# Two-layer transformer trunk: four mixing branches, cross-attention, dense FFN, mixture of experts

A Trainium2 kernel in raw Bass, and a series of changes to it. Each change is traced through the code, then its result is given.

The kernel runs a list of steps, `PLAN`, on the tensor, scalar and vector engines, each with its own instruction block that walks the steps in turn. Large weights arrive as slabs in a four-slot `ring` with one `landed` semaphore per slot. Smaller mixing weights sit in `mw`, which the sync queue loads for the first layer and the scalar queue reloads for the second. Most working buffers are carved from one `arena` and the matmul results lie in eight PSUM banks. Named semaphores with thresholds scaled by layer, chunk or unit order the engines against each other, while `link` orders dependent instructions within the vector engine and within the scalar engine.

## The inputs

The reference program's inputs, by name, type and shape:

~~~text
x: float32 [1, 256, 1024]
mem: float32 [1, 256, 1024]
positions: int32 [1, 256]
norm_mix: float32 [2, 1024]
w_in: float32 [2, 1024, 2972]
nsa_cmp_pe: float32 [2, 2, 32, 64]
nsa_cmp_w1: float32 [2, 2, 32, 64, 128]
nsa_cmp_w2: float32 [2, 2, 128, 64]
pool_w: float32 [2, 4, 64, 64]
pool_scale: float32 [2, 256]
rwkv_mu: float32 [2, 896]
rwkv_w0: float32 [2, 256]
rwkv_w2: float32 [2, 32, 256]
rwkv_a0: float32 [2, 256]
rwkv_a2: float32 [2, 32, 256]
rwkv_g2: float32 [2, 64, 256]
rwkv_v0: float32 [1, 256]
rwkv_v1: float32 [1, 1024, 32]
rwkv_v2: float32 [1, 32, 256]
rwkv_k_k: float32 [2, 256]
rwkv_k_a: float32 [2, 256]
rwkv_r_k: float32 [2, 4, 64]
rwkv_ln: float32 [2, 256]
gla_a2: float32 [2, 16, 128]
gla_ab: float32 [2, 128]
gla_norm: float32 [2, 64]
w_gate: float32 [2, 4, 1024, 1024]
b_gate: float32 [2, 4, 1024]
w_branch: float32 [2, 4, 256, 1024]
w_out: float32 [2, 1024, 1024]
norm_ca: float32 [2, 1024]
mem_norm: float32 [1024]
w_ca_q: float32 [2, 1024, 256]
w_ca_kv: float32 [2, 1024, 512]
w_ca_o: float32 [2, 256, 1024]
norm_ffn: float32 [2, 1024]
ffn_w_gate: float32 [1, 1024, 2816]
ffn_w_up: float32 [1, 1024, 2816]
ffn_w_down: float32 [1, 2816, 1024]
moe_router: float32 [1, 1024, 8]
moe_w_gate: float32 [1, 8, 1024, 2816]
moe_w_up: float32 [1, 8, 1024, 2816]
moe_w_down: float32 [1, 8, 2816, 1024]
norm_final: float32 [1024]
~~~

## The kernel

This version passes the check below. Parts that the changes do not touch are left out, as marked.

~~~python
from contextlib import ExitStack
import numpy as np
import concourse.bass as bass
from concourse import mybir
F32 = mybir.dt.float32
I32 = mybir.dt.int32
U32 = mybir.dt.uint32
ALU = mybir.AluOpType
ACT = mybir.ActivationFunctionType
AX = mybir.AxisListType.X
P = 128
DEPTH, D, SEQ, MEM = 2, 1024, 256, 256
KC = D // P
TT = SEQ // P
HD = 64
W_BR = 256
N_BR = 4
DFF, N_EXP = 2816, 8
FC = DFF // P
EPS, GN_EPS = 1e-6, 64e-5
NEG = -1e30
CMP_LEN, CMP_STRIDE = 32, 16
N_CMP = (SEQ - CMP_LEN) // CMP_STRIDE + 1
ROPE_HALF = 8
C_RW = 64
C_GL = 16
N_GL = SEQ // C_GL
OCT = 8 * P
SLAB = 3 * OCT
RING = 4
N_TM = 4
N_FM = 4
O_CMP, O_MERGE, O_OUT, O_KV, O_CQ, O_CO = 0, 4, 44, 52, 56, 58
N_OCT = 60
LAYER_SLABS = N_TM + N_FM + N_OCT // 3
FIRST_SLAB = [0, LAYER_SLABS + FC]
N_SLABS = 2 * LAYER_SLABS + FC * (1 + N_EXP)
TM_Q, TM_KS, TM_KW, TM_KC, TM_VC, TM_VS, TM_VW, TM_POOL, TM_GV, TM_END = (
    0, 256, 384, 512, 640, 768, 896, 1024, 1280, 1536)
FM_R, FM_K, FM_V, FM_LR, FM_GQ, FM_GK, FM_OG, FM_MISC = 0, 2, 4, 6, 7, 8, 9, 11
MISC_V1, MISC_GATES = 32, 64
PAR_COLS = dict(norm_mix=8, norm_ca=8, norm_ffn=8, mem_norm=8, b_gate=32, pool_scale=2, mu=7, w0=2, a0=2,
                k_k=2, k_a=2, r_k=2, ln=2, v0=2, ab=1, gnorm=1, pe=32, router=64)
PAR = {}
for _n, _c in PAR_COLS.items():
    PAR[_n] = sum(PAR_COLS[m] for m in list(PAR_COLS)[:len(PAR)])
N_PAR = sum(PAR_COLS.values())
MIX_COLS = dict(w2=256, a2=256, g2=256, v2=256, gla_a2=128, pool=256, cmp=128)
MIX = {}
for _n, _c in MIX_COLS.items():
    MIX[_n] = sum(MIX_COLS[m] for m in list(MIX_COLS)[:len(MIX)])
N_MIX = sum(MIX_COLS.values())
CON_COLS = dict(ident=128, causal=512, cmp_add=2 * N_CMP, cmp_keep=2 * N_CMP, level=6 * 128, rw_b=256, rw_k=256,
                gl_causal=128, pool=4 * 384, reset64=512, reset16=256, ones=128, chunk16=8, freq=8, iota=8)
CON = {}
for _n, _c in CON_COLS.items():
    CON[_n] = sum(CON_COLS[m] for m in list(CON_COLS)[:len(CON)])
N_CON = sum(CON_COLS.values())
PLAN = [("norm", 0)]
# ... lines 60 to 64 left out
def slabs_of(plan):
    n = 0
    for step, l in plan:
        n = {"project": FIRST_SLAB[min(l, 1)] + N_TM + N_FM, "nsa": FIRST_SLAB[min(l, 1)] + 10,
             "merge": FIRST_SLAB[min(l, 1)] + 8 + 18,
             "memory": FIRST_SLAB[min(l, 1)] + 8 + 19, "cross": FIRST_SLAB[min(l, 1)] + 8 + 20,
             "ffn": FIRST_SLAB[1], "moe": N_SLABS}.get(step, n)
    return n
def trunk(nc, stream, params, mixw, consts, x_in, mem_in, pos_in, gain_in, out):
    n_slabs = slabs_of(PLAN)
    with ExitStack() as ctx:
        def sb(name, shape, dt=F32):
            return ctx.enter_context(nc.sbuf_tensor(name, shape, dt))
        def sem(name):
            return ctx.enter_context(nc.semaphore(name))
# ... lines 80 to 87 left out
        par = sb("par", [P, DEPTH, N_PAR])
        mw = sb("mw", [P, N_MIX])
        con = sb("con", [P, N_CON])
        pos = sb("pos", [P, 3], I32)
# ... lines 92 to 95 left out
        ps = ctx.enter_context(nc.psum_tensor("ps", [P, 8 * 512], F32))
        def bank(b, n=1):
            return ps[:, b * 512:(b + n) * 512]
        class Carve:
            def __init__(self, at=0):
                self.at = at
            def __call__(self, *shape):
                n = int(np.prod(shape))
                v = arena[:, self.at:self.at + n]
                self.at += n
                assert self.at <= 17000, self.at
                names = "abcde"[:len(shape)]
                if len(shape) == 1:
                    return v
                return v.rearrange("p (" + " ".join(names) + ") -> p " + " ".join(names),
                                   **dict(zip(names, shape)))
        def parc(l, name, i=0, n=1):
            c = PAR[name] + i
            return par[:, l, c:c + n]
        def conc(name, a=0, n=None):
            c = CON[name] + a
            return con[:, c:c + (CON_COLS[name] - a if n is None else n)]
        def mixc(name, a=0, n=128):
            return mw[:, MIX[name] + a:MIX[name] + a + n]
        def spread(ap, axis, n):
            v = ap.unsqueeze(axis)
            shape = list(v.shape)
            shape[axis] = n
            return v.broadcast_to(shape)
        ident = conc("ident")
        c = Carve()
# ... lines 127 to 169 left out
        rw_ep, rw_g, rw_bt, rw_kt, rw_rk, rw_bonus = (c(2, SEQ) for _ in range(6))
        rw_s = c(2, 2, HD)
        rw_lrx = c(SEQ)
        work = c.at
# ... lines 174 to 198 left out
        c = Carve()
        fin_gain = c(D)
        fin_x = c(TT, D)
        landed = [sem(f"slab_landed_{i}") for i in range(RING)]
        slab_read = sem("slab_read")
        loads = sem("loads")
        mix_loaded = sem("mix_loaded")
        gain_loaded = sem("gain_loaded")
        stored = sem("stored")
        dve_step = sem("dve_step")
# ... lines 209 to 288 left out
        def _(sp):
# ... lines 290 to 293 left out
            sp.dma_start(pos[:, :], pos_in).then_inc(loads, 16)
            sp.dma_start(mw[:, :], mixw[0]).then_inc(mix_loaded, 16)
            for n in range(min(RING, n_slabs)):
                sp.dma_start(ring[:, n, :], stream[n]).then_inc(landed[n], 16)
# ... lines 298 to 311 left out
        def _(pe):
            reading = {"slab": -1}
            def mm(o, a, b, start=True, stop=True):
                return pe.matmul(o, a, b, start=start, stop=stop, skip_group_check=True)
            def slab(n):
                if reading["slab"] != n:
                    pe.wait_ge(landed[n % RING], 16 * (n // RING + 1))
                    reading["slab"] = n
                    reading["release"] = n > 0
                return ring[:, n % RING, :]
            def octet(l, o):
                s = slab(FIRST_SLAB[l] + N_TM + N_FM + o // 3)
                return s[:, (o % 3) * OCT:(o % 3 + 1) * OCT]
            def first(ins):
                if reading.get("release"):
                    ins.then_inc(slab_read, 1)
                    reading["release"] = False
            def turn(o, i, n=P):
                return pe.transpose(o, i, conc("ident")[0:n, 0:n])
            def norm(k):
                for kc in range(KC):
# ... lines 333 to 374 left out
            def scores(u, tt, keys):
                nk = keys.shape[2]
                for hp in range(2):
                    for h2 in range(2):
                        h = 2 * h2 + hp if u % 6 < 4 else 2 * hp + h2
                        m = mm(bank(2 * (u % 2) + h // 2)[:, (h % 2) * 256:(h % 2) * 256 + nk],
                               qpad[:, hp, h2, tt * P:(tt + 1) * P], keys[:, hp, :])
                m.then_inc(scored, 1)
            def turn_probs(u, nk):
                pe.wait_ge(exped, u + 1)
                for h in range(4):
                    for kb in range(nk // P):
                        m = turn(bank(4, 2)[:, (2 * h + kb) * P:(2 * h + kb + 1) * P],
                                 prob[:, u % 2, h, kb * P:(kb + 1) * P])
                m.then_inc(p_turned, 1)
            def weigh(u, values, nk):
                pe.wait_ge(p_copied, u + 1)
                for h in range(4):
                    for kb in range(nk // P):
                        m = mm(bank(6 + u % 2)[:, h * HD:(h + 1) * HD], probT[:, 2 * h + kb, :],
                               values(h, kb), kb == 0, kb == nk // P - 1)
                m.then_inc(att_out, 1)
            def turn_out(l, which):
                pe.wait_ge(o_added, 6 * l + (4 if which == 0 else 6))
                for cc in range(2):
                    for tt in range(TT):
                        m = turn(bank(0)[:, cc * 256 + tt * P:cc * 256 + (tt + 1) * P],
                                 o_tm[:, tt, 2 * cc:2 * cc + 2, :].rearrange("p a b -> p (a b)"))
                m.then_inc(o_turned, 1)
            def nsa(l):
# ... lines 405 to 430 left out
                if l == 0:
                    pe.wait_ge(mix_loaded, 16)
                else:
                    pe.wait_ge(mix_loaded, 32)
                for j in range(2):
                    for g in range(2):
# ... lines 437 to 451 left out
                def keys(a, tt):
                    return spread(kT[:, a, 0:P * (tt + 1)], 1, 2)
                def values(a):
                    at = TM_VS if a == 0 else TM_VW
                    return lambda h, kb: ptm[:, kb, at + (h // 2) * HD:at + (h // 2 + 1) * HD]
                scores(units[0][0], units[0][2], keys(units[0][1], units[0][2]))
                pe.wait_ge(cmp_prob, l + 1)
# ... lines 459 to 479 left out
            def pool(l):
                pe.wait_ge(o_copied, 2 * l + 1)
                for pr in range(2):
                    for g2 in range(2):
                        g = 2 * pr + g2
                        o = bank(7)[g2 * HD:(g2 + 1) * HD, pr * 256:(pr + 1) * 256]
                        for tt in range(TT):
                            u = ptm[:, tt, TM_POOL + g * HD:TM_POOL + (g + 1) * HD]
                            if tt == 0:
                                m = mm(o, u, conc("pool", 384 * g, 256), True, False)
                            else:
                                m = mm(o[:, P:2 * P], u, conc("pool", 384 * g + 256, P), False, True)
                m.then_inc(pool_d, 1)
                pe.wait_ge(pool_dc, l + 1)
# ... lines 494 to 496 left out
            def gla(l):
# ... lines 498 to 515 left out
                for hp in range(2):
                    for tt in range(TT):
                        for h2 in range(2):
                            h = 2 * hp + h2
                            o = bank(6)[h2 * HD:(h2 + 1) * HD, hp * 256 + tt * P:hp * 256 + (tt + 1) * P]
                            mm(o, ptm[:, tt, TM_GV + h * HD:TM_GV + (h + 1) * HD], gl_att[:, tt, h, :],
                               True, False)
                            for n in range(8):
                                m = mm(o[:, n * C_GL:(n + 1) * C_GL], gl_s[:, 8 * tt + n, :],
                                       gl_q[:, h, tt * P + n * C_GL:tt * P + (n + 1) * C_GL], False, n == 7)
                m.then_inc(gl_pe, 1)
                pe.wait_ge(gl_dve, 7 * l + 6)
                mm(bank(7), conc("ones"), gl_sq.rearrange("p a b -> p (a b)")).then_inc(gl_pe, 1)
            def rwkv(l):
# ... lines 530 to 577 left out
                for ch in range(4):
# ... lines 579 to 585 left out
                    for h in range(4):
                        o = bank(0)[rows, h * HD:(h + 1) * HD]
                        mm(o, rw_kr[:, h // 2, h % 2, 0, tok], rw_s[:, ch % 2, h // 2, :], True, False)
                        m = mm(o, rw_ak[:, tt, h // 2, h % 2, 0, rows], rw_v[:, tt, h * HD:(h + 1) * HD],
                               False, True)
                    m.then_inc(seq_pe, 1)
                    pe.wait_ge(seq_dve, 12 * l + 3 * ch + 1)
# ... lines 593 to 597 left out
                    for hp in range(2):
                        o = bank(3)[:, hp * P:(hp + 1) * P]
                        mm(o, rw_km[:, tt, par2, hp, :], rw_v[:, tt, hp * P:(hp + 1) * P], True, False)
                        m = mm(o, rw_bm[:, tt, par2, hp, :], rw_u[:, hp * P:(hp + 1) * P], False, True)
                    m.then_inc(seq_pe, 1)
                    for h in range(4):
                        o = bank(2)[(h % 2) * HD:(h % 2 + 1) * HD, (h // 2) * 256 + ch * C_RW:
                                    (h // 2) * 256 + (ch + 1) * C_RW]
                        mm(o, rw_s[:, ch % 2, h // 2, :], rw_kr[:, h // 2, h % 2, 1, tok], True, False)
                        mm(o, rw_v[:, tt, h * HD:(h + 1) * HD], rw_ak[:, tt, h // 2, h % 2, 1, rows],
                           False, False)
                        m = mm(o, rw_u[:, h * HD:(h + 1) * HD], rw_ab[:, tt, h // 2, h % 2, 1, rows],
                               False, True)
                    m.then_inc(seq_pe, 1)
                pe.wait_ge(rw_act, 8 * l + 7)
# ... lines 613 to 615 left out
            def merge(l):
                pe.wait_ge(o_copied, 2 * l + 1)
                pe.wait_ge(pool_o, l + 1)
                pe.wait_ge(gl_dve, 7 * (l + 1))
                pe.wait_ge(rw_out, l + 1)
                for j in range(KC):
                    for i in range(N_BR):
                        n = 32 * l + 4 * j + i
                        b = bank(n % 4)
                        if 4 * j + i >= 4:
                            pe.wait_ge(gate_used, n - 3)
                        wb = octet(l, O_MERGE + 5 * j)
                        for kc in range(2):
                            m = mm(b[:, 256:512], wb[:, (2 * i + kc) * P:(2 * i + kc + 1) * P],
                                   oT[:, 2 * i + kc, :], kc == 0, kc == 1)
                            if kc == 0:
                                first(m)
                    for i in range(N_BR):
                        n = 32 * l + 4 * j + i
                        b = bank(n % 4)
                        wg = octet(l, O_MERGE + 5 * j + 1 + i)
                        for kc in range(KC):
                            m = mm(b[:, 0:256], wg[:, kc * P:(kc + 1) * P], hT[:, kc, :], kc == 0, kc == KC - 1)
                            if kc == 0:
                                first(m)
                        m.then_inc(gate_done, 1)
                pe.wait_ge(gate_used, 32 * (l + 1))
                for kc in range(KC):
                    w = octet(l, O_OUT + kc)
                    for tt in range(TT):
                        for nb in range(2):
                            m = mm(bank(4 + 2 * tt + nb), merged[:, kc, tt * P:(tt + 1) * P],
                                   w[:, nb * 512:(nb + 1) * 512], kc == 0, kc == KC - 1)
                            if tt == 0 and nb == 0:
                                first(m)
                m.then_inc(merged_out, 1)
# ... lines 652 to 706 left out
            def down(f, at):
                w = ring[:, at % RING, :]
                for tt in range(TT):
                    for nb in range(2):
                        m = mm(bank(2 * tt + nb), hidden[:, at % 2, tt * P:(tt + 1) * P],
                               w[:, 2 * OCT + nb * 512:2 * OCT + (nb + 1) * 512], f == 0, f == FC - 1)
                return m
            def expert(c0, e0, slab0, up=0, ups=0, upe=0):
                for f in range(FC + 1):
# ... lines 716 to 726 left out
            def ffn(l):
                pe.wait_ge(h_ready, KC * (4 + 3 * l))
                expert(0, 0, LAYER_SLABS)
# ... lines 730 to 741 left out
            def final(l):
                pass
# ... lines 744 to 749 left out
        def _(act):
            n_step = [0]
            def link(ins):
                n_step[0] += 1
                ins.then_inc(act_step, 1)
                act.wait_ge(act_step, n_step[0])
            n_root = [0]
            def root(a):
                n_root[0] += 1
                act.wait_ge(root_ready, n_root[0])
                act.activation(a, a, ACT.Sqrt).then_inc(root_done, 1)
# ... lines 761 to 791 left out
            def probs(u, nk):
                act.wait_ge(score_max, u + 1)
                for h in range(4):
                    m = act.activation(prob[:, u % 2, h, 0:nk], prob[:, u % 2, h, 0:nk], ACT.Exp,
                                       bias=stat[:, 8 + 8 * (u % 2) + h:9 + 8 * (u % 2) + h],
                                       accum_out=stat[:, 12 + 8 * (u % 2) + h:13 + 8 * (u % 2) + h])
                m.then_inc(exped, 1)
            def copy_probs(u, nk):
                act.wait_ge(p_turned, u + 1)
                v = bank(4, 2).rearrange("p (h k t) -> p h k t", h=4, k=2)[:, :, 0:nk // P, :]
                o = probT.rearrange("p (h k) t -> p h k t", h=4)[:, :, 0:nk // P, :]
                act.copy(o, v).then_inc(p_copied, 1)
# ... lines 804 to 827 left out
            def pool(l):
                act.wait_ge(pool_y, l + 1)
                for pr in range(2):
                    m = act.activation(oT[:, 2 + pr, :], bank(6)[:, pr * 256:(pr + 1) * 256], ACT.Copy,
                                       scale=parc(l, "pool_scale", pr))
                m.then_inc(pool_o, 1)
            def gla(l):
                act.wait_ge(gl_dve, 7 * l + 1)
                link(act.activation(gl_e, gl_e, ACT.Exp, scale=-1.0))
                act.activation(gl_e, gl_e, ACT.Ln, bias=1.0).then_inc(gl_act, 1)
                act.wait_ge(gl_dve, 7 * l + 2)
                act.activation(gl_eq, gl_b, ACT.Exp, scale=1.0 / 16)
                act.activation(gl_dl, gl_b[:, C_GL - 1:SEQ:C_GL], ACT.Exp, scale=1.0 / 16)
                act.activation(gl_ek, gl_b, ACT.Exp, scale=-1.0 / 16)
                act.activation(gl_ke, gl_ke, ACT.Exp, scale=1.0 / 16).then_inc(gl_act, 1)
                act.activation(gl_og, pfm[:, FM_OG:FM_OG + 2, :], ACT.Silu).then_inc(gl_act, 1)
                root(gl_r)
            def rwkv(l):
                act.wait_ge(rw_dve, 7 * l + 1)
                act.activation(rw_lrx[0:32, :], pfm[0:32, FM_LR, :], ACT.Tanh)
                act.copy(rw_lrx[32:64, :], pfm[32:64, FM_LR, :])
                act.activation(rw_lrx[64:128, :], pfm[64:128, FM_LR, :], ACT.Sigmoid).then_inc(rw_act, 1)
                act.wait_ge(rw_pe, 7 * l + 1)
                for hp in range(2):
                    at = slice(hp * 256, hp * 256 + 256)
                    act.activation(rw_lw[:, hp, :], bank(0)[:, at], ACT.Sigmoid, bias=parc(l, "w0", hp))
                    act.activation(rw_a[:, hp, :], bank(1)[:, at], ACT.Sigmoid, bias=parc(l, "a0", hp))
                    if l:
                        act.activation(rw_vg[:, hp, :], bank(3)[:, at], ACT.Sigmoid, bias=parc(l, "v0", hp))
                act.copy(rw_g.rearrange("p a b -> p (a b)"), bank(2)).then_inc(rw_act, 1)
                act.wait_ge(rw_dve, 7 * l + 2)
                act.activation(rw_ep, rw_cl, ACT.Exp)
                act.activation(rw_em, rw_cl, ACT.Exp, scale=-1.0)
                act.activation(rw_clm, rw_clm, ACT.Exp).then_inc(rw_act, 1)
                root(rw_bt)
                act.wait_ge(rw_pe, 7 * l + 3)
                act.copy(rw_bonus.rearrange("p a b -> p (a b)"), bank(5)).then_inc(rw_act, 1)
                for par2 in range(2):
                    r = slice(64 * par2, 64 * par2 + 64)
                    act.mul(rw_bm[r, :, par2, :, :], bank(7)[r, :].rearrange("p (a b c) -> p a b c", a=2, b=2),
                            -1.0)
                    m = act.copy(rw_km[r, :, par2, :, :],
                                 bank(6)[r, :].rearrange("p (a b c) -> p a b c", a=2, b=2))
                m.then_inc(rw_act, 1)
                act.wait_ge(rw_pe, 7 * l + 5)
                act.wait_ge(inv_dve, 13 * l + 1)
                act.copy(rw_v.rearrange("p a b -> p (a b)"), bank(5)).then_inc(rw_act, 1)
                act.wait_ge(seq_pe, 16 * (l + 1))
                act.copy(rw_y.rearrange("p a b -> p (a b)"), bank(2)).then_inc(rw_act, 1)
                act.wait_ge(rw_pe, 7 * l + 6)
                act.copy(rw_r.rearrange("p a b -> p (a b)"), bank(4)).then_inc(rw_act, 1)
                root(rw_r)
                if l == 0:
                    act.dma_start(mw[:, :], mixw[1]).then_inc(mix_loaded, 16)
            def merge(l):
                for n in range(32 * l, 32 * l + 32):
                    j, i = (n % 32) // 4, n % 4
                    act.wait_ge(gate_done, n + 1)
                    if n % 32 >= 4:
                        act.wait_ge(gate_used, n - 3)
                    act.activation(sig[:, i, :], bank(n % 4)[:, 0:256], ACT.Sigmoid,
                                   bias=parc(l, "b_gate", 8 * i + j)).then_inc(gate_sig, 1)
            def memory(l):
                act.wait_ge(mem_done, l + 1)
                act.copy(ca_k.rearrange("p a b -> p (a b)"), bank(0)).then_inc(mem_copied, 1)
                act.copy(ca_v, bank(1, 2).rearrange("p (a b) -> p a b", a=2)[:, :, 0:256]).then_inc(mem_copied, 1)
            def cross(l):
                for tt in range(TT):
                    probs(6 * l + 4 + tt, MEM)
                for tt in range(TT):
                    copy_probs(6 * l + 4 + tt, MEM)
                act.wait_ge(o_turned, 2 * l + 2)
                act.copy(ca_oT.rearrange("p a b -> p (a b)"), bank(0)).then_inc(o_copied, 1)
            def silus(at, c, up):
                act.wait_ge(gu_done, up + (c + 1))
                act.activation(silu[:, at % 2, :], bank(4 + at % 2)[:, 0:256], ACT.Silu).then_inc(silu_done, 1)
            def ffn(l):
                for f in range(FC):
                    silus(LAYER_SLABS + f, f, 0)
            def moe(l):
                act.wait_ge(top_diff, 1)
                act.activation(pick, logit, ACT.Exp).then_inc(top_exp, 1)
                s0 = FIRST_SLAB[1] + LAYER_SLABS
                with act.Fori(0, N_EXP // 2) as i:
                    for f in range(2 * FC):
                        silus(s0 + f, FC + f, i * (2 * FC))
            def final(l):
                act.wait_ge(x_added, 1 + N_EXP)
                act.dma_start(fin_gain, gain_in).then_inc(gain_loaded, 16)
                for tt in range(TT):
                    act.activation(fin_x[:, tt, :], x[:, tt, :], ACT.Square,
                                   accum_out=stat[:, tt:tt + 1]).then_inc(fin_sq, 1)
                root(stat[:, 0:2])
            steps = dict(norm=norm, project=project, nsa=nsa, pool=pool, gla=gla, rwkv=rwkv, merge=merge,
                         memory=memory, cross=cross, ffn=ffn, moe=moe, final=final)
            act.wait_ge(loads, 80)
            act.wait_ge(trig_arg, 1)
            act.activation(trig[:, :, :, :], trig[:, :, :, :], ACT.Sin).then_inc(trig_done, 1)
            for step, l in PLAN:
                steps[step](l)
        @block.vector
        def _(dve):
            n_step = [0]
            def link(ins):
                n_step[0] += 1
                ins.then_inc(dve_step, 1)
                dve.wait_ge(dve_step, n_step[0])
            n_root = [0]
            def rooted(a, ins):
                n_root[0] += 1
                ins.then_inc(root_ready, 1)
                dve.wait_ge(root_done, n_root[0])
                link(dve.reciprocal(a, a))
            def tt_(o, a, b, op):
                return dve.tensor_tensor(o, a, b, op)
            def rope_tables():
                two_pi = 2 * np.pi
                c1 = 6.28125
                c2 = float(np.float32(np.floor((two_pi - c1) * 2.0 ** 20) / 2.0 ** 20))
                c3 = float(np.float32(two_pi - c1 - c2))
                magic = 1.5 * 2.0 ** 23
                ang = gl_z[:, 0:24]
                turns = gl_e[:, 0:48].rearrange("p (a b) -> p a b", a=2)
                posf = stat[:, 40:43]
                link(dve.tensor_copy(posf, pos[:, :]))
                link(tt_(ang.rearrange("p (a b) -> p a b", b=8), spread(posf, 2, 8), spread(conc("freq"), 1, 3),
                         ALU.mult))
                arg = trig[:, :, :, :].rearrange("p a b c -> p a (b c)")
                for s, quarter in ((0, 0.25), (1, 0.0)):
                    link(dve.tensor_scalar(turns[:, s, :], ang, 1.0 / two_pi, quarter, ALU.mult, ALU.add))
# ... lines 958 to 966 left out
            def rstd_of(s, scale, eps):
                rooted(s, dve.tensor_scalar(s, s, scale, eps, ALU.mult, ALU.add))
            def norm(k):
                dve.wait_ge(squares, TT * (k + 1))
                rstd_of(stat[:, 0:2], 1.0 / D, EPS)
                src = mem_sb if k == 0 else x
                for tt in range(TT):
                    dve.tensor_scalar(xn[:, tt, :], src[:, tt, :], stat[:, tt:tt + 1], None, ALU.mult)\
                       .then_inc(x_scaled, 1)
# ... lines 976 to 987 left out
            def rope(t1, t2, cos, sin, ta, tb, tc, td):
                tt_(ta, t1, cos, ALU.mult)
                tt_(tb, t2, sin, ALU.mult)
                tt_(tc, t2, cos, ALU.mult)
                link(tt_(td, t1, sin, ALU.mult))
                tt_(t1, ta, tb, ALU.subtract)
                return tt_(t2, tc, td, ALU.add)
            def shifted(u, tt, nk, mask, scale=0.125):
                dve.wait_ge(scored, u + 1)
# ... lines 997 to 1006 left out
            def output(u, tt, gate):
# ... lines 1008 to 1011 left out
                if gate is None:
                    tt_(o_tm[:, tt, :, :], src, spread(rs, 2, HD), ALU.mult).then_inc(o_added, 1)
                    return
                link(tt_(rs, rs, gate, ALU.mult))
                link(tt_(att_tmp, src, spread(rs, 2, HD), ALU.mult))
                tt_(o_tm[:, tt, :, :], o_tm[:, tt, :, :], att_tmp, ALU.add).then_inc(o_added, 1)
            def pad_queries(b, sem_):
                src = bank(b).rearrange("p (a t) -> p a t", a=2)
                dve.tensor_copy(qpad[0:64, :, 0, :], src[0:64])
                dve.tensor_copy(qpad[64:128, :, 1, :], src[64:128]).then_inc(sem_, 1)
            def nsa(l):
# ... lines 1023 to 1032 left out
                def table(s):
                    return spread(trig[:, s, 0:2, :], 2, 8)
                rope(heads[:, :, :, 0:8], heads[:, :, :, 8:16], table(0), table(1),
                     rope_a, rope_b, rope_c, rope_d).then_inc(roped, 1)
# ... lines 1037 to 1047 left out
                def ctable(s):
                    return spread(trig[0:N_CMP, s, 2, :], 1, 2)
                rope(k_cmp[0:N_CMP, :, 0:8], k_cmp[0:N_CMP, :, 8:16], ctable(0), ctable(1),
                     rope_a[0:N_CMP, 0, 0:2, :], rope_b[0:N_CMP, 0, 0:2, :], rope_c[0:N_CMP, 0, 0:2, :],
# ... lines 1052 to 1082 left out
            def pool(l):
                dve.wait_ge(pool_d, l + 1)
                dve.tensor_copy(poolT.rearrange("p a b -> p (a b)"), bank(7)).then_inc(pool_dc, 1)
# ... lines 1086 to 1105 left out
                tt_(gl_ke, gl_ke, pfm[:, FM_GK, :], ALU.mult).then_inc(gl_dve, 1)
                dve.wait_ge(gl_pe, 6 * l + 3)
                for tt in range(TT):
                    m = tt_(gl_k8[:, tt, :, :], spread(bank(3)[:, tt * P:(tt + 1) * P], 1, 8),
                            spread(conc("chunk16"), 2, P), ALU.mult)
                m.then_inc(gl_dve, 1)
                for tt in range(TT):
                    tt_(gl_att[:, tt, :, :], bank(1 + tt).rearrange("p (h t) -> p h t", h=4),
                        spread(conc("gl_causal"), 1, 4), ALU.mult)
                dve.wait_ge(gl_pe, 6 * l + 4)
                for n in range(N_GL - 1):
                    m = dve.scalar_tensor_tensor(out=gl_s[:, n + 1, :], in0=gl_s[:, n, :], scalar=gl_dl[:, n:n + 1],
                                                 in1=bank(4 + n // 8)[:, (n % 8) * HD:(n % 8 + 1) * HD],
                                                 op0=ALU.mult, op1=ALU.add)
                    if n < N_GL - 2:
                        link(m)
                m.then_inc(gl_dve, 1)
                dve.wait_ge(gl_pe, 6 * l + 5)
                link(dve.tensor_copy(gl_o.rearrange("p a b -> p (a b)"), bank(6)))
                tt_(gl_sq, gl_o, gl_o, ALU.mult).then_inc(gl_dve, 1)
                dve.wait_ge(gl_pe, 6 * l + 6)
                rooted(gl_r, dve.tensor_scalar(gl_r.rearrange("p a b -> p (a b)"), bank(7), EPS, None, ALU.add))
                link(tt_(gl_o, gl_o, gl_r, ALU.mult))
                dve.wait_ge(gl_act, 3 * l + 3)
                dve.scalar_tensor_tensor(out=oT[:, 6:8, :], in0=gl_o, scalar=parc(l, "gnorm"), in1=gl_og,
                                         op0=ALU.mult, op1=ALU.mult).then_inc(gl_dve, 1)
            def rwkv(l):
                d = rw_kr.rearrange("p a b c t -> p (a b c) t")
                tt_(d[:, 0:7, 1:SEQ], pfm[:, 0:7, 0:SEQ - 1], pfm[:, 0:7, 1:SEQ], ALU.subtract)
                link(dve.tensor_scalar(d[:, 0:7, 0:1], pfm[:, 0:7, 0:1], -1.0, None, ALU.mult))
                for cc in range(7):
                    m = dve.scalar_tensor_tensor(out=pfm[:, cc, :], in0=d[:, cc, :], scalar=parc(l, "mu", cc),
                                                 in1=pfm[:, cc, :], op0=ALU.mult, op1=ALU.add)
                m.then_inc(rw_dve, 1)
                dve.wait_ge(rw_dve, 7 * l + 1)
                r, k, v = (pfm[:, a:a + 2, :] for a in (FM_R, FM_K, FM_V))
                for s, t in ((rw_kr[64:128, :, 0, :, :], 0), (rw_kr[0:64, :, 1, :, :], 0)):
                    dve.memset(s, 0.0)
                for t in (rw_km, rw_bm):
                    dve.memset(t[64:128, :, 0, :, :], 0.0)
                    dve.memset(t[0:64, :, 1, :, :], 0.0)
                link(dve.memset(rw_s[:, 0, :, :], 0.0))
                for hp in range(2):
                    link(dve.tensor_scalar(rw_kk[:, hp, :], k[:, hp, :], parc(l, "k_k", hp), None, ALU.mult))
                dve.wait_ge(rw_act, 8 * l + 2)
                link(dve.tensor_scalar(rw_lw, rw_lw, -float(np.exp(-0.5)), None, ALU.mult))
                link(dve.tensor_tensor_scan(rw_cl.rearrange("p a b -> p (a b)"), conc("reset64"),
                                            rw_lw.rearrange("p a b -> p (a b)"), 0.0, ALU.mult, ALU.add))
                tt_(rw_clm, rw_cl, rw_lw, ALU.subtract).then_inc(rw_dve, 1)
                tt_(rw_sq, rw_kk, rw_kk, ALU.mult).then_inc(rw_dve, 1)
                if l == 0:
                    dve.tensor_copy(v_first[:, :, :], v)
                else:
                    link(tt_(rw_bonus, v_first[:, :, :], v, ALU.subtract))
                    link(tt_(rw_bonus, rw_bonus, rw_vg, ALU.mult))
                    link(tt_(v, v, rw_bonus, ALU.add))
                for hp in range(2):
                    link(dve.tensor_scalar(rw_k2[:, hp, :], rw_a[:, hp, :], -1.0, parc(l, "k_a", hp),
                                           ALU.add, ALU.mult))
                link(dve.scalar_tensor_tensor(out=rw_k2, in0=rw_k2, scalar=1.0, in1=k, op0=ALU.add, op1=ALU.mult))
                dve.wait_ge(rw_pe, 7 * l + 2)
                nrm = rw_bt
                rooted(nrm, dve.tensor_scalar(nrm.rearrange("p a b -> p (a b)"), bank(4), 64.0, 1e-24,
                                          ALU.mult, ALU.max))
                link(tt_(rw_kk, rw_kk, nrm, ALU.mult))
                link(tt_(rw_a, rw_kk, rw_a, ALU.mult))
                dve.wait_ge(rw_act, 8 * l + 3)
                for h2 in range(2):
                    rr = slice(64 * h2, 64 * h2 + 64)
                    tt_(rw_kr[rr, :, h2, 0, :], rw_kk[rr], rw_clm[rr], ALU.mult)
                    tt_(rw_kr[rr, :, h2, 1, :], r[rr], rw_ep[rr], ALU.mult)
                tt_(rw_bt, rw_a, rw_em, ALU.mult)
                tt_(rw_kt, rw_k2, rw_em, ALU.mult)
                for hp in range(2):
                    m = dve.scalar_tensor_tensor(out=rw_rk[:, hp, :], in0=r[:, hp, :], scalar=parc(l, "r_k", hp),
                                                 in1=rw_k2[:, hp, :], op0=ALU.mult, op1=ALU.mult)
                m.then_inc(rw_dve, 1)
                for which, dst in ((0, rw_ab), (1, rw_ak)):
                    dve.wait_ge(rw_pe, 7 * l + 3 + which)
                    if which == 1:
                        dve.wait_ge(rw_act, 8 * l + 5)
                    mask = conc("rw_k" if which else "rw_b").rearrange("p (a t) -> p a t", a=2)
                    for tt in range(TT):
# ... lines 1189 to 1203 left out
                for ch in range(4):
# ... lines 1205 to 1209 left out
                    dve.wait_ge(seq_pe, 16 * l + 4 * ch + 3)
                    new = rw_s[:, (ch + 1) % 2, :, :]
                    for h2 in range(2):
                        rr = slice(64 * h2, 64 * h2 + 64)
                        src = bank(3)[rr, 0:256].rearrange("p (a b) -> p a b", a=2)[:, :, h2 * HD:(h2 + 1) * HD]
                        m = tt_(new[rr], rw_s[rr, ch % 2, :, :], src, ALU.add)
                    link(m)
                    dec = rw_ep[:, :, ch * C_RW + C_RW - 1:ch * C_RW + C_RW].broadcast_to([P, 2, HD])
# ... lines 1218 to 1232 left out
            def merge(l):
                for n in range(32 * l, 32 * l + 32):
                    j, i = (n % 32) // 4, n % 4
                    dve.wait_ge(gate_sig, n + 1)
                    if i == 0:
                        tt_(merged[:, j, :], sig[:, i, :], bank(n % 4)[:, 256:512], ALU.mult).then_inc(gate_used, 1)
                        continue
                    link(tt_(mtmp[:, i, :], sig[:, i, :], bank(n % 4)[:, 256:512], ALU.mult))
                    tt_(merged[:, j, :], merged[:, j, :], mtmp[:, i, :], ALU.add).then_inc(gate_used, 1)
                add_to_x(4, merged_out, l + 1, x_merged)
            def add_to_x(b, sem_, n, done):
                dve.wait_ge(sem_, n)
                for tt in range(TT):
                    m = tt_(x[:, tt, :], x[:, tt, :], bank(b + 2 * tt, 2), ALU.add)
                m.then_inc(done, 1)
            def memory(l):
                pass
# ... lines 1250 to 1259 left out
            def hiddens(at, c, up):
                dve.wait_ge(silu_done, up + (c + 1))
                tt_(hidden[:, at % 2, :], silu[:, at % 2, :], bank(4 + at % 2)[:, 256:512], ALU.mult)\
                    .then_inc(hid_ready, 1)
            def ffn(l):
                for f in range(FC):
                    hiddens(LAYER_SLABS + f, f, 0)
                add_to_x(0, down_done, 1, x_added)
# ... lines 1268 to 1297 left out
            def final(l):
                dve.wait_ge(fin_sq, TT)
                rstd_of(stat[:, 0:2], 1.0 / D, EPS)
                dve.wait_ge(gain_loaded, 16)
                for tt in range(TT):
                    m = dve.scalar_tensor_tensor(out=fin_x[:, tt, :], in0=x[:, tt, :], scalar=stat[:, tt:tt + 1],
                                                 in1=fin_gain, op0=ALU.mult, op1=ALU.mult)
                m.then_inc(fin_ready, 1)
            steps = dict(norm=norm, project=project, nsa=nsa, pool=pool, gla=gla, rwkv=rwkv, merge=merge,
# ... lines 1307 to 1311 left out
def constants():
    con = np.zeros((P, N_CON), np.float32)
    def put(name, a):
        a = np.asarray(a, np.float64).reshape(P, -1)
        assert a.shape[1] == CON_COLS[name], (name, a.shape)
        con[:, CON[name]:CON[name] + a.shape[1]] = a
    p = np.arange(P)
    t = np.arange(P)
# ... lines 1320 to 1345 left out
    put("reset64", np.tile((np.arange(512) % C_RW != 0)[None], (P, 1)))
    put("reset16", np.tile((np.arange(256) % C_GL != 0)[None], (P, 1)))
    put("ones", (p[:, None] // 64 == t[None, :] // 64) / 64.0)
    put("chunk16", p[:, None] // C_GL == np.arange(8)[None, :])
    inv = (np.float32(500000.0) ** (-np.arange(0, 16, 2, dtype=np.float32) / np.float32(16))).astype(np.float32)
    put("freq", np.tile(inv[None], (P, 1)))
    put("iota", np.tile(np.arange(8)[None], (P, 1)))
    return con
def lay_out(a):
    f = np.float32
    def blocks(w):
        return w.reshape(-1, P, w.shape[1]).transpose(1, 0, 2).reshape(P, -1)
    stream = np.zeros((N_SLABS, P, SLAB), f)
    params = np.zeros((DEPTH, P, N_PAR), f)
    mixw = np.zeros((DEPTH, P, N_MIX), f)
    nsa, rw, gl = 0, 1292, 2188
    for l in range(DEPTH):
# ... lines 1363 to 1377 left out
        def put(o, block):
            stream[s0 + N_TM + N_FM + o // 3][:, (o % 3) * OCT:(o % 3 + 1) * OCT] = block
# ... lines 1380 to 1394 left out
        def small(name, v):
            v = v.reshape(-1, P).T
            params[l][:, PAR[name]:PAR[name] + v.shape[1]] = v
        small("norm_mix", a["norm_mix"][l])
        small("norm_ca", a["norm_ca"][l])
# ... lines 1400 to 1403 left out
        small("mu", a["rwkv_mu"][l])
        for name, key in (("w0", "rwkv_w0"), ("a0", "rwkv_a0"), ("k_k", "rwkv_k_k"), ("k_a", "rwkv_k_a"),
                          ("r_k", "rwkv_r_k"), ("ln", "rwkv_ln"), ("ab", "gla_ab")):
            small(name, a[key][l])
        if l:
            small("v0", a["rwkv_v0"][l - 1])
            params[l][:, PAR["router"]:PAR["router"] + 64] = blocks(a["moe_router"][0])
        small("gnorm", np.concatenate([a["gla_norm"][l]] * 2))
        small("pe", a["nsa_cmp_pe"][l])
        def mix(name, rows, v, at=0):
            mixw[l][rows, MIX[name] + at:MIX[name] + at + v.shape[1]] = v
        mix("w2", slice(0, 32), a["rwkv_w2"][l])
        mix("a2", slice(32, 64), a["rwkv_a2"][l])
        mix("g2", slice(64, 128), a["rwkv_g2"][l])
        if l:
            mix("v2", slice(MISC_V1, MISC_V1 + 32), a["rwkv_v2"][l - 1])
        mix("gla_a2", slice(0, 16), a["gla_a2"][l])
        for g in range(4):
            mix("pool", slice(64 * (g % 2), 64 * (g % 2) + 64), a["pool_w"][l, g], P * (g // 2) + 64 * (g % 2))
        for j in range(2):
            mix("cmp", slice(0, P), a["nsa_cmp_w2"][l, j], j * HD)
    def feed(s0, wg, wu, wd):
        dst = stream[s0:s0 + FC].reshape(FC, P, 3, KC, P)
        dst[:, :, 0] = wg.reshape(KC, P, FC, P).transpose(2, 1, 0, 3)
        dst[:, :, 1] = wu.reshape(KC, P, FC, P).transpose(2, 1, 0, 3)
        dst[:, :, 2] = wd.reshape(FC, P, KC, P)
    feed(LAYER_SLABS, a["ffn_w_gate"][0], a["ffn_w_up"][0], a["ffn_w_down"][0])
    for e in range(N_EXP):
        feed(FIRST_SLAB[1] + LAYER_SLABS + FC * e, a["moe_w_gate"][0, e], a["moe_w_up"][0, e],
             a["moe_w_down"][0, e])
    pos = a["positions"].reshape(SEQ)
    positions = np.zeros((P, 3), pos.dtype)
    positions[:, 0:2] = pos.reshape(TT, P).T
    positions[0:N_CMP, 2] = pos[CMP_LEN - 1::CMP_STRIDE]
    return {
        "stream": stream, "params": params, "mixw": mixw, "consts": constants(),
        "x_in": np.ascontiguousarray(a["x"].reshape(TT, P, D).transpose(1, 0, 2)),
        "mem_in": np.ascontiguousarray(a["mem"].reshape(TT, P, D).transpose(1, 0, 2)),
        "pos_in": positions,
        "gain_in": np.ascontiguousarray(np.broadcast_to(a["norm_final"][None], (P, D))),
    }
def build(arrays):
    import concourse.bacc as bacc
    def make():
        nc = bacc.Bacc("TRN2", target_bir_lowering=False, num_devices=1)
        args = [nc.dram_tensor(n, list(v.shape), mybir.dt.from_np(v.dtype), kind="ExternalInput").ap()
                for n, v in arrays.items()]
        out = nc.dram_tensor("out", [P, TT, D], F32, kind="ExternalOutput").ap()
        trunk(nc, *args, out)
        return nc
    return make()
def kernel(**inputs):
    from concourse.bass_utils import run_bass_kernel_spmd as run
    arrays = lay_out({k: np.asarray(v) for k, v in inputs.items()})
    nc = build(arrays)
    r = run(nc, [arrays], core_ids=[0])
    return r.results[0]["out"].transpose(1, 0, 2).reshape(1, SEQ, D)
~~~

## The check

Each version is built for the chip and then run in the instruction-level simulator with its race detector on. The run must end, and the outputs must be finite and agree with the reference within bounds. A version can fail by a data race (a PSUM bank conflict among them), a semaphore race, a deadlock, NaN or inf, wrong values, a read of memory that it has not written, or a refusal by the build. The simulator fills memory that was never written with NaN and refuses most reads of bytes that still belong to an earlier tile.

## Change 1, to the kernel above

~~~diff
--- before.py
+++ after.py
@@ -1144,7 +1144,7 @@
                 for t in (rw_km, rw_bm):
                     dve.memset(t[64:128, :, 0, :, :], 0.0)
                     dve.memset(t[0:64, :, 1, :, :], 0.0)
-                link(dve.memset(rw_s[:, 0, :, :], 0.0))
+                dve.memset(rw_s[:, 0, :, :], 0.0)
                 for hp in range(2):
                     link(dve.tensor_scalar(rw_kk[:, hp, :], k[:, hp, :], parc(l, "k_k", hp), None, ALU.mult))
                 dve.wait_ge(rw_act, 8 * l + 2)
@@ -1442,19 +1442,14 @@
         "pos_in": positions,
         "gain_in": np.ascontiguousarray(np.broadcast_to(a["norm_final"][None], (P, D))),
     }
-def build(arrays):
+def kernel(**inputs):
     import concourse.bacc as bacc
-    def make():
-        nc = bacc.Bacc("TRN2", target_bir_lowering=False, num_devices=1)
-        args = [nc.dram_tensor(n, list(v.shape), mybir.dt.from_np(v.dtype), kind="ExternalInput").ap()
-                for n, v in arrays.items()]
-        out = nc.dram_tensor("out", [P, TT, D], F32, kind="ExternalOutput").ap()
-        trunk(nc, *args, out)
-        return nc
-    return make()
-def kernel(**inputs):
     from concourse.bass_utils import run_bass_kernel_spmd as run
     arrays = lay_out({k: np.asarray(v) for k, v in inputs.items()})
-    nc = build(arrays)
+    nc = bacc.Bacc("TRN2", target_bir_lowering=False, num_devices=1)
+    args = [nc.dram_tensor(n, list(v.shape), mybir.dt.from_np(v.dtype), kind="ExternalInput").ap()
+            for n, v in arrays.items()]
+    out = nc.dram_tensor("out", [P, TT, D], F32, kind="ExternalOutput").ap()
+    trunk(nc, *args, out)
     r = run(nc, [arrays], core_ids=[0])
     return r.results[0]["out"].transpose(1, 0, 2).reshape(1, SEQ, D)
~~~

The change issues the vector engine's memset of `rw_s[:, 0, :, :]` in `rwkv` without `link`, and folds `build` into `kernel`. Two things are to be checked: whether the zeros in `rw_s` and the memsets before it are still complete before any later access to those buffers, and whether `kernel` still hands `trunk` the same `nc`, inputs and `out` in the same order.

The vector engine's queue is strict FIFO, as the Trainium skill's TensorE page states. Behind the memset comes `link(dve.tensor_scalar(rw_kk[:, hp, :], k[:, hp, :], parc(l, "k_k", hp), None, ALU.mult))`, whose increment is waited for, so all seven memsets are complete once that wait has passed. `n_step` is counted as the code is traced, so every later `link` asks for one fewer for each unlinked memset of `rw_s` before it, and is supplied as many fewer.

The tensor engine first reads the zeros in chunk 0, in `mm(o, rw_kr[:, h // 2, h % 2, 0, tok], rw_s[:, ch % 2, h // 2, :], True, False)`. The data in `rw_kr` come from vector products issued after that `link`, so the handover of `rw_kr` covers the zeros. The scalar engine writes the other halves of `rw_km` and `rw_bm`, after `act.wait_ge(rw_dve, 7 * l + 2)`, an increment carried by `rw_clm`, also past the `link`.

`lay_out` returns eight entries, `stream` to `gain_in`, in the order of `trunk`'s parameters. `kernel` builds `args` from `arrays.items()` and passes `nc, *args, out`, the statements that `make` held. Both places hold.

Verdict: it passes the check.

Result: the version passed the check.

## Change 2, on top of change 1

~~~diff
--- before.py
+++ after.py
@@ -913,7 +913,6 @@
                         silus(s0 + f, FC + f, i * (2 * FC))
             def final(l):
                 act.wait_ge(x_added, 1 + N_EXP)
-                act.dma_start(fin_gain, gain_in).then_inc(gain_loaded, 16)
                 for tt in range(TT):
                     act.activation(fin_x[:, tt, :], x[:, tt, :], ACT.Square,
                                    accum_out=stat[:, tt:tt + 1]).then_inc(fin_sq, 1)
@@ -1144,7 +1143,7 @@
                 for t in (rw_km, rw_bm):
                     dve.memset(t[64:128, :, 0, :, :], 0.0)
                     dve.memset(t[0:64, :, 1, :, :], 0.0)
-                dve.memset(rw_s[:, 0, :, :], 0.0)
+                link(dve.memset(rw_s[:, 0, :, :], 0.0))
                 for hp in range(2):
                     link(dve.tensor_scalar(rw_kk[:, hp, :], k[:, hp, :], parc(l, "k_k", hp), None, ALU.mult))
                 dve.wait_ge(rw_act, 8 * l + 2)
~~~

The change deletes the scalar queue's DMA of `gain_in` into `fin_gain` in `final`, and wraps the memset of `rw_s[:, 0, :, :]` in `link`. Two things are to be checked: whether the count of `dve_step` still matches `n_step` at every `link` wait, and whether `gain_loaded` reaches 16 with `fin_gain` filled before the vector engine's `final` reads it.

`link` adds one to `n_step[0]`, attaches one increment of `dve_step` and waits for that total. The memset of `rw_s[:, 0, :, :]` has only earlier vector instructions in front of it, so its increment arrives. Compared with the version it starts from, each later target and its supply rise together. This place holds.

The deleted DMA both wrote `fin_gain` and carried `.then_inc(gain_loaded, 16)`. A wait for 16 counts one transfer, and this was the one. The scalar engine's `final` now waits for `x_added`, issues two `Square` activations and `root(stat[:, 0:2])`. So `fin_sq` reaches 2, the vector engine passes `dve.wait_ge(fin_sq, TT)`, and the square root in `rstd_of` is answered. It then meets `dve.wait_ge(gain_loaded, 16)` with the semaphore at 0, and neither remaining product issues. `m.then_inc(fin_ready, 1)` never fires, and the program cannot end.

A second fault lies behind it: `fin_gain` starts at `arena` column 0, which earlier carves share, so the products would read foreign contents. The wait comes before them, so the deadlock is met first.

Verdict: it deadlocks.

Result: the version deadlocked.

~~~text
DeadlockException: Deadlock detected!
simulate(): machine quiescent with 7 timeline(s) still parked — deadlock:
  The program has branches, so an instruction said to be still to come may never run.
  Core 0: DVE is stuck at I-6887 (TensorScalarPtr, kernel.py:1302): gain_loaded (Sem107) is 0 and must be >= 16. Nothing found on this core adds to it.
  Core 0: PL is stuck at I-6902 (EventSemaphore): barrier_Pool_Activation_PE_DVE_SP_gather (Sem96) is 2 and must be >= 4. SP I-6899 (Drain, just after kernel.py:309) would add 1, but comes 2 instructions after I-114, where SP is stuck; 1 more instruction would add to it.
  Core 0: SP is stuck at I-114 (DMACopy, kernel.py:309): fin_ready (Sem186) is 0 and must be >= 1. DVE I-6888 (TensorScalarPtr, kernel.py:1302) would add 1, but comes 1 instruction after I-6887, where DVE is stuck.
[cut]
~~~

## Change 3, to the kernel above

~~~diff
--- before.py
+++ after.py
@@ -913,7 +913,6 @@
                         silus(s0 + f, FC + f, i * (2 * FC))
             def final(l):
                 act.wait_ge(x_added, 1 + N_EXP)
-                act.dma_start(fin_gain, gain_in).then_inc(gain_loaded, 16)
                 for tt in range(TT):
                     act.activation(fin_x[:, tt, :], x[:, tt, :], ACT.Square,
                                    accum_out=stat[:, tt:tt + 1]).then_inc(fin_sq, 1)
@@ -1144,7 +1143,7 @@
                 for t in (rw_km, rw_bm):
                     dve.memset(t[64:128, :, 0, :, :], 0.0)
                     dve.memset(t[0:64, :, 1, :, :], 0.0)
-                link(dve.memset(rw_s[:, 0, :, :], 0.0))
+                dve.memset(rw_s[:, 0, :, :], 0.0)
                 for hp in range(2):
                     link(dve.tensor_scalar(rw_kk[:, hp, :], k[:, hp, :], parc(l, "k_k", hp), None, ALU.mult))
                 dve.wait_ge(rw_act, 8 * l + 2)
~~~

The change deletes the scalar queue's DMA of `gain_in` into `fin_gain` in `final`, and issues the memset of `rw_s[:, 0, :, :]` without `link`. Two things are to be checked: whether `gain_loaded` reaches the 16 that the vector engine's `final` waits for, with `fin_gain` filled, and whether the zeros in `rw_s` are complete before `rwkv` on either engine reads them.

The vector engine's `final` has two waits in its own body before its products: `dve.wait_ge(fin_sq, TT)` for 2, then `dve.wait_ge(gain_loaded, 16)`. The scalar engine's two `Square` activations supply the first, and `root(stat[:, 0:2])` answers `rstd_of`. The second counted the one DMA of `gain_in`, whose `.then_inc(gain_loaded, 16)` went with the deleted line. The scalar engine's `final` ends at `root`, the tensor engine's is `pass`, and `gain_loaded` stands at 0 against 16. The vector engine parks there, so `m.then_inc(fin_ready, 1)` on its last product never fires and the run cannot end. `fin_gain` is unfilled too: it starts at `arena` column 0, shared with earlier carves. Those bytes would be read only after the wait, so the deadlock comes first.

The memset of `rw_s` is followed on the vector engine's strict FIFO queue by the linked `rw_kk` product, whose wait covers it. The tensor engine's first state matmul also takes `rw_kr`, filled later by the vector engine. The vector engine's own read follows `dve.wait_ge(seq_pe, 16 * l + 4 * ch + 3)`. The zeros are ordered; the missing transfer alone decides.

Verdict: it deadlocks.

Result: the version deadlocked.

~~~text
DeadlockException: Deadlock detected!
simulate(): machine quiescent with 7 timeline(s) still parked — deadlock:
  The program has branches, so an instruction said to be still to come may never run.
  Core 0: DVE is stuck at I-6885 (TensorScalarPtr, kernel.py:1302): gain_loaded (Sem107) is 0 and must be >= 16. Nothing found on this core adds to it.
  Core 0: PL is stuck at I-6900 (EventSemaphore): barrier_Pool_Activation_PE_DVE_SP_gather (Sem96) is 2 and must be >= 4. SP I-6897 (Drain, just after kernel.py:309) would add 1, but comes 2 instructions after I-114, where SP is stuck; 1 more instruction would add to it.
  Core 0: SP is stuck at I-114 (DMACopy, kernel.py:309): fin_ready (Sem186) is 0 and must be >= 1. DVE I-6886 (TensorScalarPtr, kernel.py:1302) would add 1, but comes 1 instruction after I-6885, where DVE is stuck.
[cut]
~~~

## Change 4, on top of change 1

~~~diff
--- before.py
+++ after.py
@@ -1144,7 +1144,7 @@
                 for t in (rw_km, rw_bm):
                     dve.memset(t[64:128, :, 0, :, :], 0.0)
                     dve.memset(t[0:64, :, 1, :, :], 0.0)
-                dve.memset(rw_s[:, 0, :, :], 0.0)
+                link(dve.memset(rw_s[:, 0, :, :], 0.0))
                 for hp in range(2):
                     link(dve.tensor_scalar(rw_kk[:, hp, :], k[:, hp, :], parc(l, "k_k", hp), None, ALU.mult))
                 dve.wait_ge(rw_act, 8 * l + 2)
~~~

The change wraps the vector engine's memset of `rw_s[:, 0, :, :]` in `link`, so that it increments `dve_step` and is waited for. Two things are to be checked: whether each wait on `dve_step` still asks for a count that the earlier increments supply, and whether the zeros in `rw_s` are ordered before the tensor engine's first read of them in `rwkv`.

`link` raises `n_step[0]`, attaches one increment of `dve_step` to the instruction it is given, and emits a wait for the new total. Every earlier linked instruction has been waited for, so when the memset is issued the count stands at `n_step` minus one, and its completion supplies the last. The memset reads no buffer and waits for no other engine. Later targets each rise, against the version it starts from, by one for each linked memset of `rw_s` before them, with as many more increments ahead of them.

After that wait the vector engine computes `rw_kk`, `rw_clm` and, past further links, `tt_(rw_kr[rr, :, h2, 0, :], rw_kk[rr], rw_clm[rr], ALU.mult)`. The tensor engine's first read of the zeros, in chunk 0, takes `rw_kr` in the same matmul, so its handover follows the zeros.

In the second layer the memset overwrites slot 0. The first layer's last matmuls on that slot belong to chunk 2 and end at `seq_pe` 12. In chunk 3 the vector engine waited for 15, so no reader remains. Both places hold.

Verdict: it passes the check.

Result: the version passed the check.

## Change 5, on top of change 4

~~~diff
--- before.py
+++ after.py
@@ -877,8 +877,6 @@
                 act.wait_ge(rw_pe, 7 * l + 6)
                 act.copy(rw_r.rearrange("p a b -> p (a b)"), bank(4)).then_inc(rw_act, 1)
                 root(rw_r)
-                if l == 0:
-                    act.dma_start(mw[:, :], mixw[1]).then_inc(mix_loaded, 16)
             def merge(l):
                 for n in range(32 * l, 32 * l + 32):
                     j, i = (n % 32) // 4, n % 4
~~~

The change deletes the scalar queue's DMA of `mixw[1]` into `mw`, with its increment of `mix_loaded`, from the end of `rwkv` in the first layer. Two things are to be checked: whether `mix_loaded` reaches the 32 that the tensor engine's `nsa` waits for in the second layer, and whether `mw` holds the second layer's weights when that layer's matmuls read it.

`sp.dma_start(mw[:, :], mixw[0]).then_inc(mix_loaded, 16)` adds 16. The deleted scalar-queue DMA of `mixw[1]` added the other 16, one full DMA increment for each layer. In the first layer the tensor engine's `nsa` takes `pe.wait_ge(mix_loaded, 16)` and passes. In the second it takes `pe.wait_ge(mix_loaded, 32)` against a count of 16 and stops.

Everything the tensor engine issues after that wait is held, including `scores` with its `m.then_inc(scored, 1)`. The vector engine's `shifted` waits for `scored` to reach `u + 1`, so that layer's scores cannot be taken, and the scalar engine's `probs` in turn waits on `score_max`. Both engines depend on the tensor engine, and the tensor engine depends on a transfer that is no longer issued. The program deadlocks in the second layer.

`mw` is a single buffer of 1536 columns and still holds `mixw[0]`. That is a second fault, since the second layer's matmuls would multiply by the first layer's weights. They stand behind the wait for 32, so the deadlock is met first.

Verdict: it deadlocks.

Result: the version deadlocked.

~~~text
DeadlockException: Deadlock detected!
simulate(): machine quiescent with 47 timeline(s) still parked — deadlock:
  core 0 I-2378: parked on DeviceAcquire { device: Engine { engine: PE, component: WAIT_STAGE }, role: OTHER, parts: DeviceParts { mask: 65535, mode: 0 } }
  core 0 I-2378: parked on SemWait { wait: SyncWait { sync_type: semaphore, id: 106, ant_name: Some("mix_loaded"), wait_mode: sem_ge_imm, wait_value: Some(32), wait_reg: None }, receive_overhead_ns: 29 }
  core 0 I-2379: parked on DeviceAcquire { device: Engine { engine: PE, component: WAIT_STAGE }, role: OTHER, parts: DeviceParts { mask: 65535, mode: 0 } }
  core 0 I-2380: parked on DeviceAcquire { device: Engine { engine: PE, component: WAIT_STAGE }, role: OTHER, parts: DeviceParts { mask: 65535, mode: 0 } }
[cut]
~~~
